# A change to a kernel

A Trainium2 kernel in Tile. Each change is traced through the code before it is run; then its result is given, and at the end why.

## The inputs

From the reference program:

~~~python
D_MODEL = 1024
BATCH = 1
SEQ = 1024
DEPTH = 1
DEC_BATCH = 8
DEC_SEQ = 1
PAST_LEN = 2048
PAGE_SIZE = 128
HEAD_DIM = 64
N_ATTN_HEADS = 16
D_ATTN = N_ATTN_HEADS * HEAD_DIM
DILATED_CONFIGS = ((128, 1), (512, 4), (2048, 16))
MAX_WINDOW = 2048
ATTN_BLOCK = 128
ROPE_THETA = 10000.0
NEG_INF = -1e30
N_SSM_HEADS = 16
SSM_HEAD_DIM = 64
D_SSM = N_SSM_HEADS * SSM_HEAD_DIM
SSM_GROUPS = 4
D_STATE = 128
CONV_WIDTH = 4
D_CONV = D_SSM + 2 * SSM_GROUPS * D_STATE
SSD_CHUNK = 128
D_MIX = D_ATTN + D_SSM
D_IN = 3 * D_ATTN + D_SSM + D_CONV + N_SSM_HEADS
SPLIT_POINTS = [D_ATTN, 2 * D_ATTN, 3 * D_ATTN, 3 * D_ATTN + D_SSM, 3 * D_ATTN + D_SSM + D_CONV]
D_FF = 4 * D_MODEL
N_MOD = 6
EPS = 1e-6
kernel_name = 'hybrid_dilated_attn_ssd_step'
_drawn_inputs = setup_inputs
def setup_inputs(seed: int = 0) -> dict:
    key = jax.random.key(seed)
    ks = jax.random.split(key, 24)
    f32 = jnp.float32
    win_buf = min(MAX_WINDOW, PAST_LEN)
    def nrm(k, shape, scale):
        return jax.random.normal(k, shape, f32) * scale
    dt0 = jnp.exp(jax.random.uniform(ks[12], (DEPTH, N_SSM_HEADS), f32, math.log(1e-3), math.log(1e-1)))
    return {
        'x_prompt': nrm(ks[0], (BATCH, SEQ, D_MODEL), 1.0),
        'x_sample': nrm(ks[1], (DEC_BATCH, DEC_SEQ, D_MODEL), 1.0),
        'c_prompt': nrm(ks[2], (BATCH, D_MODEL), 1.0),
        'c_sample': nrm(ks[3], (DEC_BATCH, D_MODEL), 1.0),
        'cache_k_win': nrm(ks[4], (DEPTH, DEC_BATCH, win_buf, N_ATTN_HEADS, HEAD_DIM), 1.0),
        'cache_v_win': nrm(ks[5], (DEPTH, DEC_BATCH, win_buf, N_ATTN_HEADS, HEAD_DIM), 1.0),
        'state_conv': nrm(ks[6], (DEPTH, DEC_BATCH, CONV_WIDTH - 1, D_CONV), 1.0),
        'state_ssm': nrm(ks[7], (DEPTH, DEC_BATCH, N_SSM_HEADS, SSM_HEAD_DIM, D_STATE), 0.1),
        'w_ada': nrm(ks[8], (DEPTH, D_MODEL, N_MOD * D_MODEL), 0.5 * D_MODEL ** -0.5),
        'b_ada': nrm(ks[9], (DEPTH, N_MOD * D_MODEL), 0.02),
        'w_in': nrm(ks[10], (DEPTH, D_MODEL, D_IN), D_MODEL ** -0.5),
        'conv_w': nrm(ks[11], (DEPTH, CONV_WIDTH, D_CONV), CONV_WIDTH ** -0.5),
        'conv_b': nrm(ks[13], (DEPTH, D_CONV), 0.02),
        'dt_bias': dt0 + jnp.log(-jnp.expm1(-dt0)),
        'a_log': jnp.log(jax.random.uniform(ks[14], (DEPTH, N_SSM_HEADS), f32, 1.0, 16.0)),
        'd_skip': 1.0 + nrm(ks[15], (DEPTH, N_SSM_HEADS), 0.1),
        'g_attn': 1.0 + nrm(ks[16], (DEPTH, D_ATTN), 0.1),
        'g_ssm': 1.0 + nrm(ks[17], (DEPTH, D_SSM), 0.1),
        'w_out': nrm(ks[18], (DEPTH, D_MIX, D_MODEL), D_MIX ** -0.5),
        'w_up': nrm(ks[19], (DEPTH, D_MODEL, D_FF), D_MODEL ** -0.5),
        'w_down': nrm(ks[20], (DEPTH, D_FF, D_MODEL), D_FF ** -0.5),
        'g_final': 1.0 + nrm(ks[21], (D_MODEL,), 0.1),
    }
def setup_inputs(seed=0):
    import zlib
    import numpy as np
    out = dict(_drawn_inputs(seed))
    spreads = {}
    factors = {}
    for name, (base, spread) in spreads.items():
        noise = np.random.default_rng([zlib.crc32(name.encode()), seed]).standard_normal(out[name].shape)
        drawn = base * np.exp(spread * noise) if base else spread * noise
        out[name] = __import__('jax').numpy.asarray(drawn.astype(out[name].dtype))
    for name, factor in factors.items():
        out[name] = (out[name] * factor).astype(out[name].dtype)
    return out
~~~

## The kernel

This version passes the check below. Parts that the changes do not touch are left out, as marked.

~~~python
import math
from contextlib import ExitStack
import numpy as np
import concourse.bass as bass
import concourse.tile as tile
from concourse import mybir
F32 = mybir.dt.float32
F32R = mybir.dt.float32r
AF = mybir.ActivationFunctionType
OP = mybir.AluOpType
PSUM = bass.MemoryType.PSUM
D = 1024
S = 1024
NB = 8
T = S + NB
KT = 8
NCH = ((0, 352), (352, 704), (704, 1032))
# ... lines 18 to 20 left out
class Trunk:
    def __init__(self, tc, I, O):
        self.tc, self.nc, self.I, self.O = tc, tc.nc, I, O
# ... lines 24 to 26 left out
    def pool(self, es, name, bufs=1, space=None, side=None):
        kw = dict(name=name, bufs=bufs, reuse_waits="tile")
        if space is not None:
            kw["space"] = space
        if side is not None:
            kw["side"] = side
        return es.enter_context(self.tc.tile_pool(**kw))
# ... lines 34 to 39 left out
    def split(self, hi, lo, src):
        self.nc.scalar.copy(hi, src)
        self.nc.vector.tensor_tensor(lo, src, f32(hi), op=OP.subtract)
    def background(self, n=1):
        for _ in range(n):
            if self.bg:
                dst, src = self.bg.pop(0)
                self.nc.sync.dma_start(dst, src)
    def mm3(self, ps, lhi, llo, rhi, rlo, first, last):
        mm = self.nc.tensor.matmul
        mm(ps, lhi, rhi, start=first, stop=False)
        mm(ps, lhi, rlo, start=False, stop=False)
        mm(ps, llo, rhi, start=False, stop=last)
    def rstd(self, pool, out, mean, shape, name):
        nc = self.nc
        w = out.shape[-1]
        t = pool.tile(shape, F32, name=name + "_t")
        t = t[..., :w] if w < shape[-1] else t
        p = slice(0, shape[0])
        nc.scalar.activation(out, mean, AF.Ln, bias=self.eps[p], scale=1.0)
        nc.scalar.activation(out, out, AF.Exp, scale=-0.5)
        nc.vector.tensor_tensor(t, out, out, op=OP.mult)
        nc.vector.scalar_tensor_tensor(t, mean, self.eps[p], t, op0=OP.add, op1=OP.mult)
        nc.vector.tensor_scalar(t, t, -0.5, 1.5, op0=OP.mult, op1=OP.add)
        nc.vector.tensor_tensor(out, out, t, op=OP.mult)
    def constants(self, es):
        nc, I = self.nc, self.I
# ... lines 67 to 90 left out
        nc, I = self.nc, self.I
# ... lines 92 to 116 left out
    def start(self, es, hp, vw, acc):
        nc, I = self.nc, self.I
# ... lines 119 to 140 left out
        ss = sb.tile([128, 9], F32, name="ss")
        nc.vector.memset(ss, 1.0)
        rs = sb.tile([128, 9], F32, name="rs")
# ... lines 144 to 157 left out
        vw.prefetch(0)
# ... lines 159 to 165 left out
        def tile_in(t):
            junk = tp.tile([128, D], F32, name="junk", tag="junk", bufs=1)
            nc.scalar.activation(junk, xt[t], AF.Square, scale=1.0 / 32, accum_out=ss[:, scol(t):scol(t) + 1])
# ... lines 169 to 174 left out
        def rows(ts):
            for t in ts:
                nc.tensor.transpose(rb[:, t * 128:(t + 1) * 128], rs[:, scol(t):scol(t) + 1].to_broadcast([128, 128]), self.ident)
        for t in range(4):
            tile_in(t)
        junk = tp.tile([128, D], F32, name="junk", tag="junk", bufs=1)
        nc.scalar.activation(junk[:NB], xs, AF.Square, scale=1.0 / 32, accum_out=ss[:NB, 4:5])
        self.rstd(sb, rs[:, 0:5], ss[:, 0:5], [128, 5], "rs")
# ... lines 183 to 185 left out
        nc.vector.tensor_copy(xT[:, :, S:T], p[:, 0, 0:64].rearrange("p (k c) -> p k c", c=8))
# ... lines 187 to 197 left out
        rows(range(4))
        nc.tensor.transpose(rbs[:, 0:8], rs[:NB, 4:5].to_broadcast([NB, 128]), self.ident[:NB, :NB])
# ... lines 200 to 203 left out
        for _ in ada:
            pass
# ... lines 206 to 212 left out
        def h_cols(a, b):
            pend = []
            W = b - a
            for k in range(KT + 2):
                if k < KT:
# ... lines 218 to 221 left out
                    pend.append(tmp)
# ... lines 223 to 226 left out
        def make_h(t, before):
            if before:
# ... lines 229 to 233 left out
                elif t == 6:
                    self.mod_sample(tp, xT[:, :, S:T], rbs[:, 0:8], 0, self.h_hi[:, :, S:T], self.h_lo[:, :, S:T])
                    nc.scalar.copy(self.hS[:, :, 0:8], f32(self.h_hi[:, :, S:T]))
                    nc.scalar.copy(self.hS[:, :, 32:40], f32(self.h_lo[:, :, S:T]))
# ... lines 238 to 240 left out
            else:
# ... lines 242 to 244 left out
                if t == 1:
                    self.rstd(sb, rs[:, 5:9], ss[:, 5:9], [128, 5], "rs")
                if t == 2:
                    rows(range(4, 8))
# ... lines 249 to 251 left out
    def mod_sample(self, pool, x, rb, blk, hi, lo):
# ... lines 253 to 257 left out
        self.split(hi, lo, ts)
class WStream:
    def __init__(self, K, pool, specs, raw_bufs=2, bufs=3, dma_ahead=2, parts=1, tag="w", bg=0):
        self.K, self.pool, self.specs = K, pool, specs
        self.raw_bufs, self.bufs, self.da, self.parts, self.tag, self.bg = raw_bufs, bufs, dma_ahead, parts, tag, bg
# ... lines 263 to 265 left out
    def prefetch(self, i):
        while self.nd < min(len(self.specs), i + self.da, self.ns + self.raw_bufs):
            shape, loads = self.specs[self.nd]
            t = self.pool.tile(list(shape), F32, name=self.tag + "_raw", tag=self.tag + "_raw", bufs=self.raw_bufs)
            for sl, src in loads:
                self.K.nc.sync.dma_start(t[sl], src)
            self.raw[self.nd] = t
            self.nd += 1
    def step(self, n=1):
        for _ in range(n):
            if self.ns >= min(len(self.specs), self.got + self.bufs):
                return
            i = self.ns
            self.prefetch(i)
            shape = list(self.specs[i][0])
            if self.pos == 0:
                self.out[i] = [self.pool.tile(shape, F32R, name=self.tag + x, tag=self.tag + x, bufs=self.bufs)
                               for x in ("_hi", "_lo")]
            L = shape[1] * shape[2] // self.parts
            sl = slice(self.pos * L, self.pos * L + L)
            flat = lambda t: t.rearrange("p k n -> p (k n)")[:, sl]
            self.K.split(*[flat(t) for t in (*self.out[i], self.raw[i])])
            self.pos += 1
            if self.pos == self.parts:
                self.pos = 0
                self.raw.pop(i)
                self.ns += 1
                self.prefetch(self.ns)
    def split_to(self, n):
        n = min(n, len(self.specs))
        while self.ns < n:
            m = self.ns
            self.step()
            assert (self.ns, self.pos) != (m, 0), "no room"
    def get(self, i):
        self.got = i
        self.split_to(i + 1)
        self.prefetch(self.ns)
        self.K.background(self.bg)
        return self.out.pop(i)
ALL = slice(None)
class Side:
    def __init__(self, gen, rate=1.0):
        self.gen, self.rate, self.debt = gen, rate, 0.0
    def advance(self, cost):
        self.debt += cost * self.rate
        while self.gen is not None and self.debt > 0:
            try:
                self.debt -= next(self.gen)
            except StopIteration:
                self.gen = None
    def finish(self):
        for _ in self.gen or ():
            pass
        self.gen, self.debt = None, 0.0
    def start(self, gen):
        self.finish()
        self.gen = gen
def run(main, *sides, finish=True):
    for cost in main:
        for s in sides:
            s.advance(cost)
    if finish:
        for s in sides:
            s.finish()
def chain(*gens):
    for g in gens:
        yield from g
class InProj:
    def win(self, a, b, k0=0, k1=KT):
        return self.I["w_in"][0].rearrange("(k p) n -> p k n", p=128)[:, k0:k1, a:b]
    def token_gemm(self, acc, tiles, kk, W, consume, consume_s, make_h=None):
        nc = self.nc
        for t in range(9):
# ... lines 340 to 342 left out
            for k in range(KT):
                hi, lo = tiles[k // kk]
                whi, wlo = hi[:, k % kk, :W], lo[:, k % kk, :W]
# ... lines 346 to 364 left out
    def v_stream(self, wp):
        specs = []
        for a, b in self.VCUTS:
            for kq in range(4):
                e = min(b, 1024)
                loads = [((ALL, ALL, slice(0, e - a)), self.win(2048 + a, 2048 + e, 2 * kq, 2 * kq + 2))]
                if b > 1024:
                    loads.append(((ALL, ALL, slice(e - a, b - a)), self.win(6144, 6160, 2 * kq, 2 * kq + 2)))
                specs.append(([128, 2, b - a], loads))
        return WStream(self, wp, specs, raw_bufs=4, bufs=5, dma_ahead=4, tag="vw")
    def proj_v_dt(self, acc, ws, sd, st, make_h):
# ... lines 376 to 378 left out
        for ci, (a, b) in enumerate(self.VCUTS):
            W, e = b - a, min(b, 1024)
            def consume(t, ps):
# ... lines 382 to 386 left out
                if t == 2 or t == 5:
                    ws.split_to(4 * ci + 5)
# ... lines 389 to 391 left out
            tiles = [ws.get(4 * ci + i) for i in range(4)]
            yield from self.token_gemm(acc, tiles, 2, W, consume, consume_s, make_h if ci == 0 else None)
# ... lines 394 to 396 left out
    def proj_qk(self, acc, wp, st):
        nc = self.nc
        seq = [(isq, c) for c in range(4) for isq in (True, False)]
        specs = [([128, KT, 256], [((ALL, ALL, ALL), self.win(c0, c0 + 256))])
                 for c0 in [(0 if isq else 1024) + 256 * c for isq, c in seq]]
        ws = WStream(self, wp, specs, raw_bufs=1, bufs=2, dma_ahead=1, parts=4, tag="cw")
        late = []
        for ci, (isq, c) in enumerate(seq):
            o = 0 if isq else 2
            col = c * 256
            def rope(out, ps, n, cos, sin):
                c = cos.unsqueeze(1).unsqueeze(1).to_broadcast([n, 4, 2, 32])
                s = sin.unsqueeze(1).unsqueeze(1).to_broadcast([n, 4, 2, 32])
                A = st.tile([128, 4, 2, 32], F32, name="rA", tag="rA")
# ... lines 411 to 417 left out
            def consume(t, ps):
# ... lines 419 to 421 left out
                late.append((dst[t * 128:(t + 1) * 128, col:col + 256], r))
                if len(late) > 1:
                    nc.sync.dma_start(*late.pop(0))
                if t % 2:
                    ws.step()
# ... lines 427 to 431 left out
            tiles = [ws.get(ci)]
            yield from self.token_gemm(acc, tiles, KT, 256, consume, consume_s)
            nc.sync.dma_start(*late.pop(0))
        nc.gpsimd.dma_start(self.q_s_d, self.q_s)
        nc.gpsimd.dma_start(self.O["k_win_sample"][:, 2047, :], self.k_s)
    def feat_gemm(self, acc, wt, col, consume):
        hi, lo = wt
        for a, b in NCH:
            ps = acc.tile([128, 512], F32, name="acc", tag="acc")
            for k in range(KT):
                w0, w1 = hi[:, k, col:col + 128], lo[:, k, col:col + 128]
# ... lines 443 to 446 left out
            self.cw.step()
            yield 1750
    def xbc_tile(self, acc, wt, col, ft, pp, out):
# ... lines 450 to 452 left out
        yield from self.feat_gemm(acc, wt, col, lambda a, b, ps: nc.scalar.copy(pre[:, 3 + a:3 + b], ps))
        nc.vector.tensor_scalar(out, pre[:, 0:S], self.vec[:, 48 + ft:49 + ft], self.vec[:, 112 + ft:113 + ft],
                                op0=OP.mult, op1=OP.add)
        for i in range(1, 4):
            j = 48 + 16 * i + ft
            nc.vector.scalar_tensor_tensor(out, pre[:, i:i + S], self.vec[:, j:j + 1], out, op0=OP.mult, op1=OP.add)
        nc.gpsimd.tensor_copy(self.preS[:, ft, :], pre[:, S:S + 11])
    def z_tile(self, acc, wt, col, out):
        yield from self.feat_gemm(acc, wt, col, lambda a, b, ps: self.nc.scalar.copy(out[:, a:b], ps))
class SSD:
# ... lines 463 to 506 left out
    def ssd_chunks(self, g, xc, yT, W, P):
# ... lines 508 to 536 left out
        def stage1b(c):
            cb = cbs[c]
            xdt, xw, Bt, CB = prep[c]
            dec = W.tile([128, 4, 128], F32, name="dec", tag="dec", bufs=2)
            for h in range(4):
                nc.vector.tensor_scalar(dec[:, h], cb[:, h], self.cum[:, c, 4 * g + h:4 * g + h + 1], 0.0,
                                        op0=OP.subtract, op1=OP.min)
            nc.scalar.activation(dec, dec, AF.Exp)
            nc.gpsimd.tensor_tensor(dec, dec, CB.unsqueeze(1).to_broadcast([128, 4, 128]), op=OP.mult)
            if c > 0:
                nc.scalar.activation(cb, cb, AF.Exp)
            prep[c] = (xdt, xw, Bt, dec)
# ... lines 549 to 553 left out
        def stage2(c, hT):
            sl = slice(c * 128, (c + 1) * 128)
            xdt, xw, Bt, G = prep.pop(c)
            Cs = cbs.pop(c)
# ... lines 558 to 603 left out
        hl = W.tile([128, 2, 128], F32, name="hl", tag="dec", bufs=2)
# ... lines 605 to 609 left out
    def ssd_tail(self, g, yT, zs, W, P):
        nc = self.nc
        for hf in range(2):
            sl = slice(512 * hf, 512 * hf + 512)
            sq = []
            for j in range(2):
# ... lines 616 to 618 left out
                sq.append(q)
# ... lines 620 to 632 left out
            for j in range(2):
                k = 136 + 2 * g + j
                nc.vector.scalar_tensor_tensor(yT[j][:, sl], yT[j][:, sl], self.vec[:, k:k + 1], r, op0=OP.mult, op1=OP.mult)
                nc.gpsimd.dma_start(self.yT_d[2 * g + j, :, sl], yT[j][:, sl])
            yield 500
class Sample:
# ... lines 639 to 650 left out
        of = o.rearrange("p r c -> p (r c)")
        nc.sync.dma_start(self.O["conv_prompt"], of[0:3])
        nc.sync.dma_start(self.O["conv_sample"][:, 2, :], of[3:11])
    def sample_ssd(self, sb, misc):
        nc, I = self.nc, self.I
# ... lines 656 to 698 left out
        live = {}
        def load(b):
            st = sb.tile([128, 8, 128], F32, name="stS", tag="stS", bufs=3)
            nc.sync.dma_start(st, I["state_ssm"][0, b].rearrange("(hp a) p n -> (a p) hp n", a=2))
            bb = sb.tile([128, 8, 128], F32, name="bbS", tag="bbS")
            nc.sync.dma_start(bb, bass.AP(tensor=self.bc_d.tensor, offset=self.bc_d.offset + b * 128,
                                          ap=[[0, 128], [NB * 128, 8], [1, 128]]))
            live[b] = st, bb
        load(0)
        yield 4000
        for b in range(NB):
            st, bb = live.pop(b)
# ... lines 711 to 721 left out
            if b + 1 < NB:
                load(b + 1)
# ... lines 724 to 738 left out
        self.rstd(sb, r, mn, [128, 4, NB], "rsS")
# ... lines 740 to 743 left out
    def decode(self, sb, misc):
        nc, I = self.nc, self.I
        rows = (slice(1920, 2048), slice(1536, 2048, 4), slice(0, 2048, 16))
# ... lines 747 to 749 left out
        q_s, k_s = [sb.tile([128, D], F32, name="dkv", tag="dkv", bufs=4)[:NB] for _ in range(2)]
# ... lines 751 to 759 left out
        def fetch(n, src):
            b, c = divmod(n, 3)
            t = sb.tile([128, D], F32, name="dkv", tag="dkv", bufs=4)
            nc.sync.dma_start(t, src[b, rows[c], :])
# ... lines 764 to 772 left out
        for n in range(24):
            b, c = divmod(n, 3)
            pd = kvs.pop(n)
# ... lines 776 to 793 left out
        es = sb.tile([128, 1], F32, name="des")
        nc.scalar.activation(P, p[:, 0:384], AF.Exp, bias=mi[:, 0:1], scale=-1.0, accum_out=l)
        nc.scalar.activation(es, sl, AF.Exp, bias=mi[:, 0:1], scale=-1.0)
        nc.vector.scalar_tensor_tensor(l, es, 3.0, l, op0=OP.mult, op1=OP.add)
        nc.vector.reciprocal(l, l)
        nc.vector.tensor_scalar(P, P, l, None, op0=OP.mult)
        nc.vector.scalar_tensor_tensor(es, es, 3.0, l, op0=OP.mult, op1=OP.mult)
# ... lines 801 to 817 left out
        for b in range(NB):
            nc.vector.tensor_copy(pp[:, :, :, 0:4], PT[:, :, 16 * b:16 * b + 16].rearrange("p c (q h) -> p c q h", q=4))
            p = misc()
            for c in range(3):
# ... lines 822 to 824 left out
                vt = kvs.pop(n)
# ... lines 826 to 856 left out
        self.rstd(sb, r, mn, [128, NB], "drs")
# ... lines 858 to 861 left out
class Attention:
    def attention(self, ld, stk0, ps_t, env):
# ... lines 864 to 867 left out
        A, B = 0, 1
# ... lines 869 to 887 left out
        def prep(j):
# ... lines 889 to 895 left out
            parts = [(n, t0) for n in "qk" for t0 in (0, 4)]
            hls = [halves(*parts[0])]
            yield
            hls.append(halves(*parts[1]))
            yield
            for i, (n, t0) in enumerate(parts):
                for a in range(2):
                    if t0 == 0:
                        stacks[n, a] = stks[j % 2].tile([128, S], F32R, name=n + "s", tag=n + "s", bufs=2)
# ... lines 905 to 908 left out
                    if a == 0 and i + 2 < 4:
                        hls.append(halves(*parts[i + 2]))
                    yield
            out = []
            for a in range(2):
                w = stks[j % 2].tile([128, S], F32R, name="kw", tag="kw", bufs=2)
# ... lines 915 to 917 left out
                out.append((stacks["q", a], ks, w))
            heads[j] = out
        def cols(t, kind, lo, hi):
            if kind == B:
                return t[:, 128 * lo:128 * hi]
            return t.rearrange("p (r t u) -> p t r u", r=4, u=32)[:, lo:hi]
        stats, oTs, done = {}, {}, set()
        def span(u):
            j, kind, i = u
            lo = max(i - 1, 0) if kind == A else i - i % 2
            return lo, i + 1
        Ps, PTs = {}, {}
        def scores(n):
            j, kind, i = u = units[n]
            lo, hi = span(u)
            W = 128 * (hi - lo)
            if i == 0:
                stats[j, kind] = pb.tile([128, 8, 2, 2], F32, name="st", tag="st", bufs=4)
# ... lines 936 to 939 left out
            for a in range(2):
# ... lines 941 to 945 left out
                nc.tensor.matmul(out, q, cols(ks, kind, lo, hi), start=True, stop=False)
                nc.tensor.matmul(out, q, cols(kw, kind, lo, hi), start=False, stop=True)
# ... lines 948 to 950 left out
        def exps(n):
            j, kind, i = u = units[n]
            lo, hi = span(u)
            W = 128 * (hi - lo)
# ... lines 955 to 958 left out
        def transposes(n):
            lo, hi = span(units[n])
            P = Ps.pop(n)
            p = ps_t.tile([128, 2, 2, 128], F32, name="pt", tag="pt")
            for b in range(hi - lo):
# ... lines 964 to 966 left out
            (nc.vector.tensor_copy if n % 3 < 2 else nc.scalar.copy)(PT[:, :hi - lo], p[:, :hi - lo])
            PTs[n] = PT
        ops = {}
        def pv(n):
            j, kind, i = u = units[n]
            lo, hi = span(u)
            PT = PTs.pop(n)
# ... lines 974 to 977 left out
            for b in range(hi - lo):
                for a in range(2):
                    nc.tensor.matmul(o[64 * a:64 * a + 64, i % 4], v[:, lo + b, 64 * a:64 * a + 64], PT[:, b, a],
                                     start=(b == 0), stop=(b == hi - lo - 1))
# ... lines 982 to 989 left out
        def merge(j):
            stB = stats.pop((j, B))
# ... lines 992 to 996 left out
            for _ in range(8):
                yield
            stA = stats.pop((j, A))
# ... lines 1000 to 1006 left out
            nc.scalar.activation(e, e, AF.Exp)
            yield
            nc.vector.tensor_tensor(J[:, :, :, 1], J[:, :, :, 1], e, op=OP.mult)
            nc.vector.tensor_tensor(m, J[:, A, :, 1], J[:, B, :, 1], op=OP.add)
            nc.vector.reciprocal(m, m)
            nc.vector.tensor_tensor(e, e, m.unsqueeze(1).to_broadcast([128, 2, 16]), op=OP.mult)
            while j not in done:
                yield
            oA, oB = oTs.pop((j, A)), oTs.pop((j, B))
            ev = e.rearrange("p k (c a) -> p k c a", a=2)
            for c0 in (0, 4):
                out = o_tok[:, c0:c0 + 4, 128 * j:128 * j + 128].rearrange("p c (a d) -> p c a d", a=2)
                t = pb.tile([128, 4, 2, 64], F32, name="mt", tag="mt", bufs=2)
                for kind, dst in ((A, out), (B, t)):
                    p = ps_t.tile([128, 4, 128], F32, name="pt", tag="pt")
                    for c in range(4):
                        nc.tensor.transpose(p[:, c], (oA, oB)[kind][:, c0 + c], self.ident)
                    nc.vector.tensor_tensor(dst, p.rearrange("p c (a d) -> p c a d", a=2),
                                            ev[:, kind, c0:c0 + 4].unsqueeze(3).to_broadcast([128, 4, 2, 64]), op=OP.mult)
                    yield
                nc.gpsimd.tensor_tensor(out, out, t, op=OP.add)
        units = [(j, kind, i) for j in range(8) for kind in (B, A) for i in range(8)]
        N = len(units)
        load_qk(0)
        load_v(0)
        yield 4000
        for _ in prep(0):
            yield 1500
        load_qk(1)
        yield None
        o_tok, stk1, pb, ps_s, ps_o, mask = env
        stks.append(stk1)
        extra = []
        for n in range(N + LP):
            j, i = divmod(n, 16)
            if n < N:
                if i == 0 and j < 7:
                    extra.append(prep(j + 1))
                if i == 2 and j < 7:
                    load_v(j + 1)
                if i == 14 and j < 6:
                    load_qk(j + 2)
                scores(n)
            if 0 <= n - LE < N:
                exps(n - LE)
            if 0 <= n - LT < N:
                transposes(n - LT)
            if 0 <= n - LP < N:
                pv(n - LP)
                if (n - LP) % 16 == 15:
                    done.add((n - LP) // 16)
            if (n - LE) % 16 == 8 and n < N:
                extra.append(merge(j))
            extra = [g for g in extra if next(g, 1) is None]
            yield 1400
        while extra:
            extra = [g for g in extra if next(g, 1) is None]
            yield 400
class Rest:
    def gated(self, m, a, b, ps, blk):
        nc = self.nc
        e = min(b, S)
        nc.vector.scalar_tensor_tensor(self.x1[:, m, a:e], ps[:, :e - a], self.mod[:, blk, m, 0:1], self.x1[:, m, a:e],
                                       op0=OP.mult, op1=OP.add)
        if b > S:
            t = self.sm.tile([128, NB], F32, name="gs", tag="gs", bufs=3)
            nc.vector.tensor_tensor(t, ps[:, e - a:b - a], self.mod[:, blk, m, 1:9], op=OP.mult)
            nc.vector.tensor_tensor(self.x1[:, m, e:b], self.x1[:, m, e:b], t, op=OP.add)
    def out_half(self, acc, ws, w0, xs, after):
        for m in range(8):
            whi, wlo = ws.get(w0 + m)
            for n, (a, b) in enumerate(NCH):
                hi, lo = xs[n]
                W = b - a
                ps = acc.tile([128, 512], F32, name="acc", tag="acc")
                for k in range(KT):
                    self.mm3(ps[:, :W], whi[:, k], wlo[:, k], hi[:, k, :W], lo[:, k, :W], k == 0, k == KT - 1)
                    if k < KT - 1:
                        yield 430
                self.gated(m, a, b, ps[:, :W], 2)
# ... lines 1087 to 1132 stand in the diff
        aas = []
        def attn_cols(n):
            a, b = NCH[n]
            e = min(b, S)
            hi, lo = pair(n, "a")
            aas.append((hi, lo))
            if b > S:
                self.split(hi[:, :, e - a:b - a], lo[:, :, e - a:b - a], self.aTs)
            for k in range(KT):
                p = tps.tile([128, 512], F32, name="otr", tag="otr")
                c = a
                while c < e:
                    t, p0 = divmod(c, 128)
                    w = min(128 - p0, e - c)
                    nc.tensor.transpose(p[:, c - a:c - a + w], o_tok[p0:p0 + w, t, 128 * k:128 * k + 128],
                                        self.ident[p0:p0 + w, p0:p0 + w])
                    c += w
                g = self.vec[:, 128 + k:129 + k]
                p = p[:, :e - a]
                nc.scalar.activation(hi[:, k, :e - a], p, AF.Copy, scale=g)
                nc.vector.scalar_tensor_tensor(lo[:, k, :e - a], p, g, f32(hi[:, k, :e - a]), op0=OP.mult, op1=OP.subtract)
                yield 430
        cols = Side(None)
        def after_y(m, n):
            if m == 7:
# ... lines 1158 to 1163 stand in the diff
            norm.advance(c)
            cols.advance(c)
        sq = self.sq
        def after_a(m, n):
            a, b = NCH[n]
            if m == 0:
                nc.scalar.activation(sq[:, a:b], self.x1[:, m, a:b], AF.Square, scale=1.0 / 32)
            else:
                t = self.sm.tile([128, 352], F32, name="sq_t", tag="sq_t", bufs=2)
                nc.scalar.activation(t[:, :b - a], self.x1[:, m, a:b], AF.Square, scale=1.0 / 32)
                nc.vector.tensor_tensor(sq[:, a:b], sq[:, a:b], t[:, :b - a], op=OP.add)
        run(self.out_half(acc, ws, 8, aas, after_a), cols)
    def phase_mlp(self, es):
        nc, I = self.nc, self.I
        hp = self.pool(es, "h2p")
        up = self.pool(es, "up", bufs=2)
        st = self.pool(es, "mst", bufs=2)
        rp = self.pool(es, "mr")
        wp = self.pool(es, "mw", side="right")
        acc = self.pool(es, "macc", bufs=6, space=PSUM)
        specs = []
        U = lambda b: ([128, KT, 256], [((ALL, ALL, ALL), I["w_up"][0].rearrange("(k p) n -> p k n", p=128)[:, :, 256 * b:256 * b + 256])])
        Dn = lambda b: ([128, 2, 1024], [((ALL, ALL, ALL), I["w_down"][0].rearrange("(k p) n -> p k n", p=128)[:, 2 * b:2 * b + 2, :])])
        seq = [("u", 0)]
        for b in range(16):
            if b < 15:
                seq.append(("u", b + 1))
            seq.append(("d", b))
        specs = [(U if s == "u" else Dn)(b) for s, b in seq]
        ws = WStream(self, wp, specs, raw_bufs=1, bufs=3, dma_ahead=2, parts=4, tag="mw", bg=2)
        ws.prefetch(0)
        h_hi = hp.tile([128, KT, T], F32R, name="h2_hi")
        h_lo = hp.tile([128, KT, T], F32R, name="h2_lo")
        first = ws.get(0)
        for n, (a, b) in enumerate(NCH):
            W = b - a
            m = acc.tile([128, 512], F32, name="acc", tag="acc")
            nc.tensor.matmul(m[:, :W], self.ones, self.sq[:, a:b], start=True, stop=True)
            r = self.sq[:, a:b]
            self.rstd(rp, r, m[:, :W], [128, 352], "r2")
            e = min(b, S)
            for k in range(KT):
                t = st.tile([128, 352], F32, name="t2", tag="t2")
                nc.vector.scalar_tensor_tensor(t[:, :e - a], self.x1[:, k, a:e], self.mod[:, 4, k, 0:1], r[:, :e - a],
                                               op0=OP.mult, op1=OP.mult)
                nc.scalar.activation(h_hi[:, k, a:e], t[:, :e - a], AF.Identity, bias=self.mod[:, 3, k, 0:1], scale=1.0)
                nc.vector.scalar_tensor_tensor(h_lo[:, k, a:e], t[:, :e - a], self.mod[:, 3, k, 0:1], f32(h_hi[:, k, a:e]),
                                               op0=OP.add, op1=OP.subtract)
            if b > S:
                self.mod_sample(st, self.x1[:, :, S:T], r[:, e - a:W], 3, h_hi[:, :, S:T], h_lo[:, :, S:T])
        us = {}
        def up_block(b, w):
            whi, wlo = w
            u_hi = up.tile([128, 2, T], F32R, name="u_hi", tag="u_hi")
            u_lo = up.tile([128, 2, T], F32R, name="u_lo", tag="u_lo")
            us[b] = (u_hi, u_lo)
            for n, mm in [(n, mm) for n in range(3) for mm in range(2)]:
                a, e = NCH[n]
                W = e - a
                ps = acc.tile([128, 512], F32, name="acc", tag="acc")
                for k in range(KT):
                    c = slice(128 * mm, 128 * mm + 128)
                    self.mm3(ps[:, :W], whi[:, k, c], wlo[:, k, c], h_hi[:, k, a:e], h_lo[:, k, a:e], k == 0, k == KT - 1)
                r = st.tile([128, 352], F32, name="ur", tag="ur")
                nc.scalar.activation(r[:, :W], ps[:, :W], AF.Relu)
                nc.vector.tensor_tensor(r[:, :W], r[:, :W], r[:, :W], op=OP.mult)
                self.split(u_hi[:, mm, a:e], u_lo[:, mm, a:e], r[:, :W])
                ws.step()
        def down_block(b, w, order):
            whi, wlo = w
            u_hi, u_lo = us.pop(b)
            for i, (n, m) in enumerate(order):
                if i % 6 == 3:
                    ws.step()
                a, e = NCH[n]
                ps = acc.tile([128, 512], F32, name="acc", tag="acc")
                for k in range(2):
                    c = slice(128 * m, 128 * m + 128)
                    self.mm3(ps[:, :e - a], whi[:, k, c], wlo[:, k, c], u_hi[:, k, a:e], u_lo[:, k, a:e], k == 0, k == 1)
                self.gated(m, a, e, ps[:, :e - a], 5)
        order = [(n, m) for m in range(8) for n in range(3)]
        for i, (s, b) in enumerate(seq):
            w = first if i == 0 else ws.get(i)
            if s == "u":
                up_block(b, w)
            else:
                down_block(b, w, order if b < 15 else [(n, m) for n in range(3) for m in range(8)])
    def phase_final(self, es):
        nc = self.nc
        st = self.pool(es, "fin", bufs=2)
        ps = self.pool(es, "fps", bufs=3, space=PSUM)
        gb = st.tile([128, D], F32, name="gb", bufs=1)
        nc.sync.dma_start(gb, self.I["g_final"].unsqueeze(0).to_broadcast([128, D]))
        for t in range(9):
            n = 128 if t < 8 else NB
            p = ps.tile([128, KT, 128], F32, name="fp", tag="fp")
            for k in range(KT):
                nc.tensor.transpose(p[:n, k], self.x1[:, k, 128 * t:128 * t + n], self.ident)
            pf = p.rearrange("p k c -> p (k c)")
            o = st.tile([128, D], F32, name="fo", tag="fo", bufs=3)
            ss = st.tile([128, 1], F32, name="fss", tag="fss")
            rs = st.tile([128, 1], F32, name="frs", tag="frs")
            nc.scalar.activation(o[:n], pf[:n], AF.Square, scale=1.0 / 32, accum_out=ss[:n])
            self.rstd(st, rs[:n], ss[:n], [n, 1], "frs")
            nc.vector.scalar_tensor_tensor(o[:n], pf[:n], rs[:n], gb[:n], op0=OP.mult, op1=OP.mult)
            nc.sync.dma_start(self.O["y_prompt"][128 * t:128 * t + 128] if t < 8 else self.O["y_sample"], o[:n])
class Kernel(Trunk, InProj, SSD, Sample, Attention, Rest):
    def setup_background(self):
        for src, dst in ((self.I["cache_k_win"], self.O["k_win_sample"]), (self.I["cache_v_win"], self.O["v_win_sample"])):
            for b in range(NB):
                s = src[0, b].rearrange("t h d -> t (h d)")
                for a in range(0, 2047, 512):
                    e = min(a + 512, 2047)
                    self.bg.append((dst[b, a:e], s[a + 1:e + 1]))
    def emit(self, upto=99):
        tc, nc, I, O = self.tc, self.nc, self.I, self.O
        self.xT_d = tc.dram_tile([128, KT, T], F32, name="xT_d")
        self.yT_d = tc.dram_tile([8, 128, S], F32, name="yT_d")
        self.q_d = tc.dram_tile([S, D], F32, name="q_d")
        self.q_s_d = tc.dram_tile([NB, D], F32, name="q_s_d")
        self.cumT_d = tc.dram_tile([128, 128], F32, name="cumT_d")
        self.st_d = tc.dram_tile([2, S, 4], F32, name="st_d")
        self.bc_d = tc.dram_tile([8, NB, 128], F32, name="bc_d")
        self.slf_d = tc.dram_tile([NB, 16], F32, name="slf_d")
        self.es_d = tc.dram_tile([NB, 16], F32, name="es_d")
        self.setup_background()
        with ExitStack() as top:
            top.enter_context(tc.manual_schedule())
            self.constants(top)
            ef = top.enter_context(ExitStack())
            env = []
            attn = self.phase_in(upto, ef, env)
            if upto < 6:
# ... lines 1297 to 1303 stand in the diff
            xp = self.pool(top, "x1p")
            self.x1 = xp.tile([128, KT, T], F32, name="x1")
            self.sm = self.pool(top, "sm")
            self.sq = xp.tile([128, T], F32, name="sqsum")
            with ExitStack() as es:
                self.phase_out(es, o_tok)
            eo.close()
            if upto < 8:
                return
            with ExitStack() as es:
                self.phase_mlp(es)
            with ExitStack() as es:
# ... lines 1316 to 1322 stand in the diff
        ps_s = self.pool(es, "a_ps", bufs=3, space=PSUM)
        ps_o = self.pool(es, "a_po", bufs=1, space=PSUM)
# ... lines 1325 to 1331 stand in the diff
            hp = self.pool(es, "h", side="right")
            sd = self.pool(es, "sd", side="right")
            self.tri = sd.tile([128, 128], F32, name="tri")
            acc = self.pool(es, "acc", bufs=4, space=PSUM, side="right")
            with ExitStack() as eb:
                wp = self.pool(eb, "vw", side="right")
                vws = self.v_stream(wp)
                make_h, aw, asb, st = self.start(eb, hp, vws, acc)
                nc.sync.dma_start(self.tri, I["k_tri"])
                aps = self.pool(eb, "ada_ps", space=PSUM)
                def ada():
                    self.ada_load(aw, 8)
                    self.ada_load(aw, 9)
                    for r in (1, 2):
                        yield from self.ada_round(aw, asb, aps, r, 2, 24)
                run(self.proj_v_dt(acc, vws, sd, st, make_h), Side(ada(), 0.18))
            el = es.enter_context(ExitStack())
            P = self.pool(el, "ssd_ps", space=PSUM)
            if upto < 2:
                return
            sd2 = self.pool(el, "sd2")
            W = self.pool(el, "ssd_w")
            zp = self.pool(el, "zp", bufs=2)
            xcp = [None, self.pool(el, "xc1")]
            yTs = [W.tile([128, S], F32, name=f"yT{j}", bufs=1) for j in range(2)]
            ec = es.enter_context(ExitStack())
            xcp[0] = self.pool(ec, "xc0")
            pp = self.pool(ec, "pre", bufs=2)
            wp = self.pool(ec, "cw", side="right")
            fts = lambda g: [2 * g, 2 * g + 1, 8 + g, 12 + g]
            order = [4096 + 128 * ft for ft in fts(0)]
            for g in range(4):
                if g < 3:
                    order += [4096 + 128 * ft for ft in fts(g + 1)]
                order += [3072 + 128 * (2 * g + j) for j in range(2)]
            specs = [([128, KT, 128], [((ALL, ALL, ALL), self.win(c, c + 128))]) for c in order]
            ws = WStream(self, wp, specs, raw_bufs=2, bufs=3, dma_ahead=2, parts=2, tag="cw")
            self.cw = ws
            wi = [0]
            xcs, zss = {}, {}
            def nextw():
                wi[0] += 1
                return ws.get(wi[0] - 1)
            def xbc(g):
                pool = xcp[g % 2]
                xc = [pool.tile([128, S], F32, name=f"xc{i}", tag=f"xc{i}", bufs=1) for i in range(4)]
                for i, ft in enumerate(fts(g)):
                    yield from self.xbc_tile(acc, nextw(), 0, ft, pp, xc[i])
                for i in range(4):
                    nc.scalar.activation(xc[i], xc[i], AF.Silu)
                xcs[g] = xc
            def zz(g):
                z = [zp.tile([128, T], F32, name=f"z{j}", tag=f"z{j}") for j in range(2)]
                for j in range(2):
                    yield from self.z_tile(acc, nextw(), 0, z[j])
                for j in range(2):
                    nc.scalar.activation(z[j], z[j], AF.Silu)
                    nc.gpsimd.tensor_copy(self.zS[:, 2 * g + j, :], z[j][:, S:T])
                zss[g] = z
            def ssd(g):
                if g:
                    yield 1500
                    yield from self.ssd_tail(g - 1, yTs, zss[g - 1], W, P)
                yield from self.ssd_chunks(g, xcs[g], yTs, W, P)
            def rest():
                yield from ssd(3)
                yield from self.ssd_tail(3, yTs, zss[3], W, P)
                el.close()
                self.rope_eng = nc.vector
                ps_m = self.pool(ef, "misc", bufs=1, space=PSUM)
                misc = lambda: ps_m.tile([128, 512], F32, name="misc", tag="misc")
                ps_t = self.pool(ef, "a_pt", bufs=3, space=PSUM)
                with ExitStack() as e:
                    sb = self.pool(e, "s_ssd")
                    yield from self.conv_out(sb, misc)
                    yield from self.sample_ssd(sb, misc)
                ld = self.pool(ef, "a_ld")
                stk = self.pool(ef, "a_stk0")
                attn.append(self.attention(ld, stk, ps_t, env))
                while (c := next(attn[0])) is not None:
                    yield c
            attn = []
            with ExitStack() as e2:
                sb = self.pool(e2, "set_sb")
                run(xbc(0), Side(self.ssd_setup(sd2, sb, P)))
            for g in range(3):
                run(chain(xbc(g + 1), zz(g)), Side(ssd(g)))
            side = Side(rest())
            self.rope_eng = nc.gpsimd
            run(zz(3), side, finish=False)
            ec.close()
            with ExitStack() as ed:
                st = self.pool(ed, "rope", bufs=3, side="right")
                wp = self.pool(ed, "qkw", side="right")
# ... lines 1426 to 1431 left out
                run(self.proj_qk(acc, wp, st), side)
            return attn[0]
def constants():
# ... lines 1435 to 1448 left out
    c, s = tab(np.arange(S))
# ... lines 1450 to 1461 left out
_INS = ["x_prompt", "x_sample", "c_prompt", "c_sample", "cache_k_win", "cache_v_win", "state_conv", "state_ssm", "w_ada",
        "b_ada", "w_in", "conv_w", "conv_b", "dt_bias", "a_log", "d_skip", "g_attn", "g_ssm", "w_out", "w_up", "w_down",
# ... lines 1464 to 1479 left out
    I = {n: nc.dram_tensor("in_" + n, a.shape, mybir.dt.from_np(a.dtype), kind="ExternalInput").ap() for n, a in arrays.items()}
# ... lines 1481 to 1483 left out
def kernel(**inputs):
    import concourse.bacc as _bacc
    from concourse.bass_utils import run_bass_kernel_spmd as _run
# ... lines 1487 to 1491 left out
    return tuple(r.results[0]["out_" + n] for n, _ in _OUTS)
~~~

## The check

Each version is built for the chip and then run in the instruction-level simulator with its race detector on. The run must end, and the outputs must be finite and agree with the reference within bounds. A version can fail by a data race, a semaphore race, a deadlock, NaN or inf, wrong values, a read of memory that it has not written, or a refusal by the build. The simulator fills memory that was never written with NaN and refuses most reads of bytes that still belong to an earlier tile. Tile gives a tile its slot at its first write; tiles of one tag take their slots in the order in which the code first writes them, while other ready work may be reordered; a deadlock over slots is found when the kernel is built.

## Change 1, to the kernel above

~~~diff
--- before.py
+++ after.py
@@ -1087,46 +1087,60 @@
                 after(m, n)
                 ws.step()
                 yield 430
+    def out_prefetch(self, es):
+        wp = self.pool(es, "ow", side="right")
+        st = self.pool(es, "yt", bufs=4, side="right")
+        rows = lambda m, k0: self.I["w_out"][0].rearrange("(k p) n -> p k n", p=128)[:, k0:k0 + 8, 128 * m:128 * m + 128]
+        specs = [([128, KT, 128], [((ALL, ALL, ALL), rows(m, k0))]) for k0 in (8, 0) for m in range(8)]
+        ws = WStream(self, wp, specs, raw_bufs=2, bufs=2, dma_ahead=2, parts=2, tag="ow")
+        def load(n, k):
+            a, b = NCH[n]
+            e = min(b, S)
+            yt = st.tile([128, 2, 352], F32, name="yt", tag="yt")
+            self.nc.sync.dma_start(yt[:, :, :e - a], self.yT_d[k:k + 2, :, a:e].rearrange("k p s -> p k s"))
+            return yt
+        self.out_pre = ws, st, load, [load(0, k) for k in range(0, KT, 2)]
+        ws.prefetch(0)
+        yield 20000
+        ws.step(2)
     def phase_out(self, es, o_tok):
         nc = self.nc
         hl = self.pool(es, "mixp")
-        st = self.pool(es, "mixst", bufs=2)
         dec = self.pool(es, "s_dec")
-        wp = self.pool(es, "ow", side="right")
+        ws, st, load, first = self.out_pre
         acc = self.pool(es, "oacc", bufs=4, space=PSUM)
         tps = self.pool(es, "otp", bufs=3, space=PSUM)
         ps_m = self.pool(es, "om", bufs=1, space=PSUM)
         misc = lambda: ps_m.tile([128, 512], F32, name="misc", tag="misc")
-        rows = lambda m, k0: self.I["w_out"][0].rearrange("(k p) n -> p k n", p=128)[:, k0:k0 + 8, 128 * m:128 * m + 128]
-        specs = [([128, KT, 128], [((ALL, ALL, ALL), rows(m, k0))]) for k0 in (8, 0) for m in range(8)]
-        ws = WStream(self, wp, specs, raw_bufs=2, bufs=2, dma_ahead=2, parts=2, tag="ow")
-        ws.prefetch(0)
         pair = lambda n, c: [hl.tile([128, KT, 352], F32R, name=f"{c}_{x}{n}", tag=f"m_{x}{n}") for x in ("hi", "lo")]
         ys = []
-        for n, (a, b) in enumerate(NCH):
+        def y_cols(n):
+            a, b = NCH[n]
+            e = min(b, S)
             hi, lo = pair(n, "y")
-            e = min(b, S)
+            ys.append((hi, lo))
             for k in range(0, KT, 2):
-                yt = st.tile([128, 2, 352], F32, name="yt", tag="yt", bufs=3)
-                nc.sync.dma_start(yt[:, :, :e - a], self.yT_d[k:k + 2, :, a:e].rearrange("k p s -> p k s"))
+                yt = first.pop(0)
                 self.split(hi[:, k:k + 2, :e - a], lo[:, k:k + 2, :e - a], yt[:, :, :e - a])
+                if n < 2:
+                    first.append(load(n + 1, k))
+                yield 800
             if b > S:
                 self.split(hi[:, :, e - a:b - a], lo[:, :, e - a:b - a], self.yTs)
-            ys.append((hi, lo))
             for m in range(8):
                 if m * 3 // 8 == n:
                     nc.sync.dma_start(self.x1[:, m], self.xT_d[:, m])
         def attn_norm():
-            ss = st.tile([128, 8, 2], F32, name="a_ss", bufs=1)
-            rs = st.tile([128, 8], F32, name="a_rs", bufs=1)
+            ss = dec.tile([128, 8, 2], F32, name="a_ss", bufs=1)
+            rs = dec.tile([128, 8], F32, name="a_rs", bufs=1)
             for t in range(8):
                 for h in range(2):
-                    junk = st.tile([128, 704], F32, name="a_j", tag="yt", bufs=3)[:, :512]
+                    junk = tps.tile([128, 512], F32, name="otr", tag="otr")
                     nc.scalar.activation(junk, o_tok[:, t, 512 * h:512 * h + 512], AF.Square, scale=1.0 / 32,
                                          accum_out=ss[:, t, h:h + 1])
                 yield 3000
             nc.vector.tensor_tensor(ss[:, :, 0], ss[:, :, 0], ss[:, :, 1], op=OP.add)
-            self.rstd(st, rs, ss[:, :, 0], [128, 8], "a_rs")
+            self.rstd(dec, rs, ss[:, :, 0], [128, 8], "a_rs")
             for t in range(8):
                 nc.vector.tensor_scalar(o_tok[:, t], o_tok[:, t], rs[:, t:t + 1], None, op0=OP.mult)
                 yield 2000
@@ -1158,6 +1172,9 @@
                 if n == 2:
                     deco.finish()
                 cols.start(attn_cols(n))
+        for _ in y_cols(0):
+            pass
+        cols.start(chain(y_cols(1), y_cols(2)))
         deco, norm = Side(self.decode(dec, misc)), Side(attn_norm())
         for c in self.out_half(acc, ws, 0, ys, after_y):
             deco.advance(c)
@@ -1297,7 +1314,7 @@
                 return
             eo = top.enter_context(ExitStack())
             o_tok = self.pool(eo, "o_tok", side="right").tile([128, 8, D], F32, name="o_tok")
-            self.phase_attn(o_tok, ef, env, attn)
+            self.phase_attn(o_tok, ef, env, attn, eo)
             ef.close()
             if upto < 7:
                 return
@@ -1316,7 +1333,7 @@
                 self.phase_final(es)
             while self.bg:
                 self.background()
-    def phase_attn(self, o_tok, es, env, attn):
+    def phase_attn(self, o_tok, es, env, attn, eo):
         nc = self.nc
         stk = self.pool(es, "a_stk1")
         pb = self.pool(es, "a_pb")
@@ -1325,7 +1342,10 @@
         mask = pb.tile([128, 2, 256], F32, name="mask", bufs=1)
         nc.sync.dma_start(mask, self.I["k_mask"])
         env.extend((o_tok, stk, pb, ps_s, ps_o, mask))
-        run(attn)
+        def later():
+            yield 120 * 1400
+            yield from self.out_prefetch(eo)
+        run(attn, Side(later()))
     def phase_in(self, upto, ef, env):
         nc, I = self.nc, self.I
         with ExitStack() as es:
~~~

### Trace

1. The diff, in order.
 - `out_prefetch(es)` is new. It opens the right-side pools `ow` and `yt` (bufs=4), builds the `w_out` WStream, defines `load(n, k)`, issues four loads of chunk 0 and `ws.prefetch(0)`, yields 20000, then calls `ws.step(2)`.
 - `phase_out`: pool `mixst` goes, and `ws, st, load, first` come from `self.out_pre`. The y loop becomes the generator `y_cols(n)`.
 - `attn_norm`: `ss`, `rs` and the rstd scratch move to `dec`. The junk output moves to a PSUM tile, tag `otr`.
 - `y_cols(0)` is drained first, and `y_cols(1)` and `y_cols(2)` run on the side `cols`.
 - `phase_attn` takes `eo` and runs attention with `Side(later())`.

2. When does `out_prefetch` run? `later` yields 120 * 1400 = 168000. `attn` resumes past its `yield None` and yields 1400 for each n. The first advance starts `later` and leaves debt 1400 - 168000. After 120 yields the debt is 0, which is not above 0; yield 121 makes it 1400 and enters `out_prefetch`. N is 128, so the main loop still runs. The debt becomes -18600. Whatever is left is drained by `s.finish()` in `run`. `self.out_pre` is therefore set before `phase_out` on every path that gets there.

3. Are the DRAM bytes written before `load(0, k)`? `yT_d` is written in `ssd_tail` by `nc.gpsimd.dma_start(self.yT_d[2 * g + j, :, sl], ...)`. The last call, `ssd_tail(3, ...)`, is in `rest()` before the attention generator is created, and `run(self.proj_qk(...), side)` finishes that side. All eight rows are emitted before `phase_attn`. The Trainium skill says that a DMA reading what another DMA wrote needs a wait on the first one's completion semaphore. `yT_d` is a `dram_tile`, whose accesses Tile tracks, so the read waits on the write. `w_out` is an input.

4. Pool lifetimes. `ow` and `yt` enter `eo`, above `o_tok` on the right. `ef.close()` frees only pools that are left-side or PSUM. `x1p`, `sm` and the `phase_out` pools then open on the left. `eo.close()` follows `phase_out`, after the last read of `ow`. No right-side pool is closed beneath a live one.

5. Space. During attention the right side gains `ow`: raw 2 x 4096, hi 2 x 4096, lo 2 x 4096 = 24576 bytes; and `yt`: 4 x 2816 = 11264. Together 35840 bytes per partition, 35 KiB. Known beside it: `o_tok` 32768, and two stack pools of three tags x 2 x 4096 = 24576 each. The sizes in `a_ld`, much of `a_pb` and the constants are left out, so the total cannot be formed. Before attention the right side held `h` (2 x 33024 bytes) and `qkw` (8192 + 4 x 8192 = 40960 bytes), both closed by now. In `phase_out` the growth is 11264 - 3 x 2816 = 2816 bytes less a few dozen. This stays an open risk, not a finding.

6. WStream slots. `prefetch(0)` gives nd < min(16, 0 + 2, 0 + 2), so two raw loads into two slots. The first step of `step(2)` allocates out[0] hi/lo and splits half; the second splits the rest, sets ns = 1 and calls `prefetch(1)`, whose third load reuses raw slot 0 after both halves were read. The initial `got` is left out: 0 permits ns < 2 and -1 permits ns < 1, and both let spec 0 be split. `ws.get(0)` later finds ns = 1 and pops out[0]. For m = 1, got = 1 permits ns up to 3, so specs 1 and 2 occupy the two slots once spec 0's readers are emitted. The last get, 15, is capped by `len(self.specs)`. No tile waits on a later instruction.

7. The list `first` and the four `yt` slots. Chunk 0, k=0: pop load(0,0), split, then append load(1,0), which reuses the slot just read. k=2, 4, 6 are alike, leaving load(1,0..6). Chunk 1 pops those and appends load(2,0..6). Chunk 2 pops four and appends nothing. At most four are live. Widths match between load and split: 352, 352 and 1024 - 704 = 320. Each reuse waits on ACT and DVE splits emitted before it, so no slot cycle forms.

8. Can `out_half` read a mix tile before it is written, now that chunks 1 and 2 are lazy? `hi, lo = xs[n]` at m = 0 needs `ys[n]`. Each (m, n) yields seven times in k plus once, eight yields of 430. `cols` calls `next` for the j-th time once 430*i > 800*(j-1).
 - Calls 1 to 4 (chunk 1, all k): i = 1, 2, 4, 6. Chunk 1 is first read after i = 8, so it is complete.
 - Call 5: 430*8 = 3440 > 3200, at i = 8. It ends `y_cols(1)`, loads x1 rows 3 to 5, starts `y_cols(2)` and appends `ys[2]`.
 - Calls 6, 7, 8: i = 10, 12, 14 (4300 > 4000, 5160 > 4800, 6020 > 5600). All k of chunk 2 are written.
 - Call 9: i = 15 (6450 > 6400). It splits `self.yTs` into columns 320 to 328 and loads x1 rows 6 and 7.
 Chunk 2 is first read after i = 16. Its sample columns come one yield earlier: narrow, but fixed in the emission order. Tile then orders matmuls after splits. The suspicion closes.

9. x1 rows: m*3//8 is 0 for m = 0..2, 1 for 3..5, 2 for 6 and 7. Rows 0 to 2 are loaded in the drained `y_cols(0)`, before `gated(0, ...)`. Rows 3 to 5 come at i = 8 and rows 6 and 7 at i = 15, while m = 3 starts only after 72 yields. Every row is loaded before `gated` updates it.

10. Reuse of `cols`. `cols.start(attn_cols(n))` first calls `finish()`. The first start is at m = 7, n = 0, long after i = 15, so the chain is exhausted. `pair(0, "a")` then takes tag `m_hi0` after the last y reader of chunk 0. `attn_cols` needs a normalised `o_tok`: `attn_norm` costs 8*3000 + 8*2000 = 40000, against (7*24 + 7)*430 = 75250 by that point.

11. The PSUM junk. `nc.scalar.activation(junk, o_tok..., accum_out=ss...)` has an fp32 output of 512 columns, one bank. The Trainium skill's PSUM page lets ScalarE write 4-byte dtypes there, and says such writes leave `has_written` alone. Later transposes into `otr` therefore meet the bit state that earlier PE writes left, and in transpose mode they move data with no sum across instructions. Do the banks fit? 4 + 3 + 1 = 8, unchanged. Do accesses collide? Matmuls write `oacc` banks, decode uses `om`, and `otr` transposes start only after norm ends, with slot reuse waited on by Tile. The junk values are never read; only `accum_out` is, and it is in SBUF.

12. `dec` now holds `a_ss`, `a_rs` and `a_rs_t` beside decode's tiles. The printed names there are `dkv`, `des` and `drs_t`, all distinct. Other names are left out. `ss` is filled for all t and h before the add, and `rs` is written by rstd before `rs[:, t:t + 1]` is read.

13. Weighing. No ordering, slot or value fault appears. The riskiest new access is the chunk 2 read, including sample columns 320 to 328, which closes at call 9 with 6450 > 6400 before yield 16. What remains is the 35 KiB beside the attention pools, whose total cannot be formed; a refusal for space is the main alternative. The forecast is a pass.

Verdict before the run: it passes the check (chance of passing: 80 in 100).

### Result

The version passed the check.

## Why change 1 passed

A near version deadlocked:

~~~text
DeadlockException: Deadlock detected!
Tile a_j_11602 (needed by I-11603, InstActivation from kernel.py::1139) is waiting for a slot of tag 'yt' of pool 'yt' (bufs=4); all of that tag's slots are held by yt_11569, yt_11573, yt_11577, yt_11581.
If the tiles on a line above must be live at the same time, raise bufs= for their tag or give some of them another tag.
  line 1510, in kernel: build(nc, arrays)
  line 1502, in build: with tile.TileContext(nc) as tc:
~~~

From that version to this one:

~~~diff
--- before.py
+++ after.py
@@ -1136,5 +1136,5 @@
             for t in range(8):
                 for h in range(2):
-                    junk = st.tile([128, 704], F32, name="a_j", tag="yt")[:, :512]
+                    junk = tps.tile([128, 512], F32, name="otr", tag="otr")
                     nc.scalar.activation(junk, o_tok[:, t, 512 * h:512 * h + 512], AF.Square, scale=1.0 / 32,
                                          accum_out=ss[:, t, h:h + 1])
~~~

The fragile place is the `yt` tag, four slots deep. `y_cols(0)` pops and splits each chunk-0 tile, then runs `first.append(load(n + 1, k))`. When it is drained, all four slots hold chunk-1 tiles. Their splits are emitted only when `cols` advances, and the loop calls `norm.advance(c)` before `cols.advance(c)`. The first junk of `attn_norm` is therefore emitted before the first chunk-1 split.

This version keeps that junk out of the tag: `junk = tps.tile([128, 512], F32, name="otr", tag="otr")`. A junk tile has no later reader, so its `otr` slot frees after its own ACT write, and the transposes of `attn_cols` come later.

The near version took it from `st` with `tag="yt"`. Its message names `a_j_11602` waiting while four `yt` tiles hold every slot. Those are likely the four chunk-1 loads: the ids step by 4, which fits one tile, one DMA and the two instructions of a split per trip. The slot frees only after a `scalar.copy` that stands behind the waiting activation on ACT.

The rule of first writes in code order comes from the check's text, the full tag from the message, and the order on ACT from the kernel's `tc.manual_schedule()`, under which each engine issues its instructions in the order written. In the kernel before the change every `yt` tile was split in the eager loop before `attn_norm` began, so sharing the tag was safe.

On a chip. No chip run of this version is shown, and a pass in the simulator leaves that open.

The trace in hindsight. The forecast was right. Step 7 decided it for the `yt` slots: four live tiles, each reuse behind splits already emitted. Step 11 saw the junk move to PSUM and weighed banks and collisions, but did not say that leaving tag `yt` is what prevents a slot cycle, and step 13 named the chunk-2 read the riskiest new access and a refusal for space the main alternative. Recounted, calls 5 and 9 fall at yields 8 and 15, the prefetch starts at yield 121, and the added pools take 35840 bytes, as written. Steps 5, 6 and 12 rested partly on left-out lines. Step 11's clause that transposes move data "with no sum across instructions" was a guess for fp32, since the skill states it only for 1- and 2-byte elements. The pass settles the space doubt of step 5 for the build.

To carry over. When loads become a prefetch whose readers are emitted lazily, list every other user of that tag and check that none is first written between the prefetch that fills all slots and the first reader that frees one.
